# A change to a kernel

A Trainium2 kernel in Tile. Each change is traced through the code before it is run; then its result is given, and at the end why.

## The inputs

From the reference program:

~~~python
D_MODEL = 1024
BATCH = 1
SEQ = 256
DEPTH = 2
GRID_W = 64
CTX_LEN = 256
F_GROUPS = 4
F_GROUP_DIM = 128
F_WIDTH = F_GROUPS * F_GROUP_DIM
DN_HEADS = 4
DN_HEAD_DIM = 128
DN_WIDTH = DN_HEADS * DN_HEAD_DIM
DN_CONV = 5
DN_CHUNK = 64
DA_HEADS = 4
DA_QK_DIM = 64
DA_V_DIM = 2 * DA_QK_DIM
DA_QK_WIDTH = DA_HEADS * 2 * DA_QK_DIM
DA_WIDTH = DA_HEADS * DA_V_DIM
Q_BLOCK = 128
ROPE_THETA = 10000.0
D_FF = 4 * D_MODEL
N_BRANCH = 3
NORM_EPS = 1e-6
IN_SPLITS = (F_WIDTH, 3 * DN_WIDTH, DN_WIDTH, 4 * DN_HEADS, DA_QK_WIDTH, DA_QK_WIDTH, DA_WIDTH, N_BRANCH * D_MODEL)
D_IN = sum(IN_SPLITS)
kernel_name = 'hybrid_fourier_deltanet_diffattn_dit'
_drawn_inputs = setup_inputs
def setup_inputs(seed: int = 0) -> dict:
    key = jax.random.key(seed)
    ks = jax.random.split(key, 24)
    f32 = jnp.float32
    def dense(k, shape, fan_in, gain=1.0):
        return jax.random.normal(k, shape, f32) * (gain * fan_in ** -0.5)
    def gain_vec(k, shape):
        return 1.0 + 0.02 * jax.random.normal(k, shape, f32)
    dt = jnp.exp(jax.random.uniform(ks[11], (DEPTH, 2, DN_HEADS), f32, math.log(1e-3), math.log(1e-1)))
    return {
        'x': jax.random.normal(ks[0], (BATCH, SEQ, D_MODEL), f32),
        'c': jax.random.normal(ks[1], (BATCH, D_MODEL), f32),
        'ctx': jax.random.normal(ks[2], (BATCH, CTX_LEN, D_MODEL), f32),
        'c_ctx': jax.random.normal(ks[3], (D_MODEL,), f32),
        'norm1': gain_vec(ks[4], (DEPTH, D_MODEL)),
        'norm2': gain_vec(ks[5], (DEPTH, D_MODEL)),
        'w_ada': dense(ks[6], (DEPTH, D_MODEL, 6 * D_MODEL), D_MODEL, 0.5),
        'b_ada': 0.02 * jax.random.normal(ks[7], (DEPTH, 6 * D_MODEL), f32),
        'w_in': dense(ks[8], (DEPTH, D_MODEL, D_IN), D_MODEL),
        'conv_w': dense(ks[9], (DEPTH, DN_CONV, 3 * DN_WIDTH), DN_CONV),
        'a_log': jnp.log(jax.random.uniform(ks[10], (DEPTH, 2, DN_HEADS), f32, 1.0, 16.0)),
        'dt_bias': dt + jnp.log(-jnp.expm1(-dt)),
        'dn_gain': gain_vec(ks[12], (DEPTH, DN_HEAD_DIM)),
        'lam_vecs': 0.1 * jax.random.normal(ks[13], (DEPTH, 4, DA_QK_DIM), f32),
        'da_gain': gain_vec(ks[14], (DEPTH, DA_V_DIM)),
        'w_f': dense(ks[15], (DEPTH, F_WIDTH, D_MODEL), F_WIDTH),
        'w_dn': dense(ks[16], (DEPTH, DN_WIDTH, D_MODEL), DN_WIDTH),
        'w_da': dense(ks[17], (DEPTH, DA_WIDTH, D_MODEL), DA_WIDTH),
        'w_o': dense(ks[18], (DEPTH, D_MODEL, D_MODEL), D_MODEL),
        'w_mlp1': dense(ks[19], (DEPTH, D_MODEL, D_FF), D_MODEL),
        'w_mlp2': dense(ks[20], (DEPTH, D_FF, D_MODEL), D_FF),
        'final_norm': gain_vec(ks[21], (D_MODEL,)),
    }
def setup_inputs(seed=0):
    import zlib
    import numpy as np
    out = dict(_drawn_inputs(seed))
    spreads = {}
    factors = {'norm1': 8.0,
     'norm2': 4.398,
     'dn_gain': 8.0,
     'lam_vecs': 8.0,
     'da_gain': 64.0,
     'final_norm': 7.695}
    for name, (base, spread) in spreads.items():
        noise = np.random.default_rng([zlib.crc32(name.encode()), seed]).standard_normal(out[name].shape)
        drawn = base * np.exp(spread * noise) if base else spread * noise
        out[name] = __import__('jax').numpy.asarray(drawn.astype(out[name].dtype))
    for name, factor in factors.items():
        out[name] = (out[name] * factor).astype(out[name].dtype)
    return out
~~~

## The kernel

This version passes the check below. Parts that the changes do not touch are left out, as marked.

~~~python
import bisect
import math
from contextlib import ExitStack, contextmanager
from functools import partial
import numpy as np
import concourse.bass as bass
import concourse.tile as tile
from concourse import mybir
F32 = mybir.dt.float32
F32R = mybir.dt.float32r
F16 = mybir.dt.float16
I32 = mybir.dt.int32
AF = mybir.ActivationFunctionType
ALU = mybir.AluOpType
AX = mybir.AxisListType
P = 128
D = 1024
KT = 8
L = 256
T = 512
DEPTH = 2
HEADS = 4
EPS = 1e-6
GRID_W = 64
BIG = -(2.0 ** 100)
LAM_INIT = [0.8 - 0.6 * math.exp(-0.3 * l) for l in range(DEPTH)]
NLVL = 7
NC = L // 2 + 1
LAT = ((1.2, 1.0), (0.6, 0.6))
POST = (5.0, 4.0)
GATE = (1.0, 9.0)
CORE = (2.4, 0.8, 0.6, 5.0)
NRM = (1.4, 3.0)
EARLY = 3
TAKE = [2] * 11 + [1, 1, 0, 0, 0]
NP = 3
MV = [4, 2, 2, 0, 0, 0, 0, 0]
KO = [0, 1, 2, 5, 6, 7, 3, 4]
JOIN = [0, 0, 0, 1, 2, 7]
LN2 = math.log(2.0)
FWD = (2, 3, 0, 1)
BWD = (3, 2, 1, 0)
C_DN, C_U, C_DA, C_Z, C_GF, C_PF, C_GA, C_PA, C_GD, C_PD, C_WO, C_M1, C_M2 = (
    0, 12, 16, 28, 32, 40, 44, 52, 56, 64, 68, 76, 108)
N_CHUNK = 140
K_ID, K_NOT, K_TRI, K_STRI, K_COS, K_SIN, K_CC = 0, 128, 256, 512, 768, 1024, 1280
K_KEEP = 512
K_END = 1536
S_BADA = 0
S_N1 = S_BADA + DEPTH * 48
S_N2 = S_N1 + DEPTH * 8
S_FN = S_N2 + DEPTH * 8
S_DNG = S_FN + 8
S_DAG = S_DNG + DEPTH
S_CONV = S_DAG + DEPTH
S_END = S_CONV + DEPTH * 60
R_AL = 0
R_DT = R_AL + DEPTH * 8
R_LAM = R_DT + DEPTH * 8
R_END = R_LAM + DEPTH * 256
def constants():
# ... lines 62 to 82 left out
    k[:, K_COS:K_COS + L] = np.tile(np.cos(ang), (4, 1))
# ... lines 84 to 91 left out
def rope_order():
    order = []
    for h in range(HEADS):
        for m in range(2):
            for half in range(2):
                for axis in range(2):
                    b = h * P + m * 64 + axis * 32 + half * 16
                    order += list(range(b, b + 16))
    return np.array(order)
def bcast(ap, n):
    return ap.unsqueeze(2).broadcast_to([ap.shape[0], ap.shape[1], n])
SHIFT = ((0, 48), (80, 0))
PAD = {"y": (48, 0), "yd": (40, 104), "a": ((0, 112), (0, 0))}
def pad(pool, w):
    if w:
        pool.tile([P, w], F32, name="pad")
class Weave:
    def __init__(self, tc):
        self.tc, self.pe = tc, tc.nc.tensor
        self.time, self.marks, self.places, self.counts = 0.0, [], [], True
    def account(self, x, passes):
        if self.counts:
            self.time += passes * math.prod(x.shape[1:]) / 2400
            self.marks.append(self.time)
            self.places.append(self.tc.cur_priority)
    def matmul(self, out, a, b, start, stop, behind=None):
        place = self.tc.cur_priority
        if behind is not None:
            self.tc.cur_priority = 0
        ins = self.pe.matmul(out, a, b, start=start, stop=stop)
        if behind is not None:
            self.tc.cur_priority = place
            self.tc.add_manual_dep(ins.ins, behind.ins.name, mybir.DependencyInfo(mybir.DependencyClass.NoSync, mybir.DependencyReason.DATA), reason="behind")
        self.account(b, 4 if b.dtype == F32 else 1)
        return ins
    def transpose(self, out, a, ident):
        self.pe.transpose(out, a, ident)
        self.account(ident, 4)
    @contextmanager
    def chain(self):
        end, self.counts = self.tc.cur_priority, False
        def at(t):
            i = bisect.bisect_left(self.marks, t)
            self.tc.cur_priority = self.places[i] if i < len(self.places) else max(end, self.tc.cur_priority)
        yield at
        self.counts, self.tc.cur_priority = True, max(end, self.tc.cur_priority)
def body(tc, A, dbg=None):
    nc = tc.nc
    weave = Weave(tc)
    V, S, G, PE = nc.vector, nc.scalar, nc.gpsimd, weave
    es = ExitStack()
    def show(name, ap):
        if dbg and name in dbg:
            nc.sync.dma_start(dbg[name], ap)
    cst = es.enter_context(tc.tile_pool(name="cst", bufs=1, reuse_waits="tile"))
    psp = es.enter_context(tc.tile_pool(name="psp", bufs=2, space=bass.MemoryType.PSUM, reuse_waits="tile"))
    hp = es.enter_context(tc.tile_pool(name="hp", bufs=1, reuse_waits="tile"))
    hs = [[], []]
    for t_, at_ in zip(("hh", "hl"), SHIFT):
        t = hp.tile([P, KT * T + max(at_)], F32R, name=t_)
# ... lines 152 to 154 left out
    wp = wx.enter_context(tc.tile_pool(name="wp", bufs=3, reuse_waits="tile"))
    free_banks = ["pg"]
    turn = [0]
    def bank(tag=None):
        if tag is None:
            turn[0] += 1
            tag = free_banks[turn[0] % len(free_banks)]
        return (pap[0] if tag == "pa" else psp).tile([P, 512], F32, tag=tag, name=tag)
    pap, pax = [None], ExitStack()
    def pa_banks(name, bufs):
        pax.close()
        pap[0] = pax.enter_context(tc.tile_pool(name=name, bufs=bufs, space=bass.MemoryType.PSUM))
    pa_banks("pa", 2)
    def abank():
        return bank("pa")
    def abanks():
        return pap[0].tile([P, 2, 512], F32, tag="pa", name="pa")
    def dbank():
        return bank("pd")
    def cbank():
        return bank("pc")
    def raw_tile(src, w=1024):
        r = wp.tile([P, 1024], F32, tag="raw", name="raw", bufs=4)
        nc.sync.dma_start(r[:, :w], src)
        return r[:, :w]
    turn_dn = [0]
    def load_w(l, n, pair=None, eng=V):
        if l == 1 and n < C_U:
            eng = (G, V)[turn_dn[0] % 2]
            turn_dn[0] += 1
        r = raw_tile(A["wck"][l, n])
        if pair is None:
            hi = wp.tile([P, 1024], F32R, tag="whi", name="whi")
            lo = wp.tile([P, 1024], F32R, tag="wlo", name="wlo")
        else:
            hi, lo = pair[:, 0], pair[:, 1]
        S.copy(hi, r)
        eng.tensor_tensor(out=lo, in0=r, in1=hi.bitcast(F32), op=ALU.subtract)
        return hi.rearrange("p (k c) -> p k c", c=P), lo.rearrange("p (k c) -> p k c", c=P)
    def mm3(ps, wh, wl, xh, xl, first, last):
        PE.matmul(ps, wh, xh, start=first, stop=False)
        PE.matmul(ps, wl, xh, start=False, stop=False)
        PE.matmul(ps, wh, xl, start=False, stop=last)
    def gemm(w, X, n, k0=0, kts=KT, t0=0):
        ps = bank()
        for k in range(kts):
            mm3(ps[:, :n], w[0][:, k0 + k], w[1][:, k0 + k], X[0][:, k, t0:t0 + n], X[1][:, k, t0:t0 + n], k == 0, k == kts - 1)
        return ps
    def step_of(jobs, k, t0, n, order=range(KT), X=hs[0]):
        for ps, w, m in jobs:
            mm3(ps[0:m, t0:t0 + n], w[0][:, k], w[1][:, k], X[0][:, k, t0:t0 + n], X[1][:, k, t0:t0 + n], k == order[0], k == order[-1])
    def split(src, hi, lo):
        S.copy(hi, src)
        V.tensor_tensor(out=lo, in0=src, in1=hi.bitcast(F32), op=ALU.subtract)
    cT = cst.tile([P, 8, 2], F32, name="cT")
    nc.sync.dma_start(cT, A["cT"])
    kc = cst.tile([P, K_KEEP], F32, name="kc")
    nc.scalar.dma_start(kc, A["kc"][:, 0:K_KEEP])
    sm = cst.tile([P, S_END], F32, name="sm")
    rows = cst.tile([P, R_LAM], F32, name="rows")
    ident = kc[:, K_ID:K_ID + P]
    one32 = cst.tile([P, P], F32, name="one32")
    V.memset(one32, 1.0)
    oneD = cst.tile([P, P], F32, name="oneD")
    V.memset(oneD, 1.0 / D)
    epsc = cst.tile([P, 1], F32, name="epsc")
    V.memset(epsc, EPS)
    rbias = cst.tile([P, 1], F32, name="rbias")
    V.memset(rbias, 0.5 * LN2 * (127 - 0.043))
    sc_ = cst.tile([P, 8, 2], F32, name="sc_")
# ... lines 225 to 227 left out
    ada = [cst.tile([P, 48, 2], F32, name=f"ada{l}") for l in range(DEPTH)]
    dram = es.enter_context(tc.tile_pool(name="dram", bufs=1, space=bass.MemoryType.DRAM))
    crow = dram.tile([2, 1024], F32, name="crow")
    def cond_rows(pool):
        cb = pool.tile([P, 2, 1024], F32, name="cb")
        nc.gpsimd.dma_start(cb, crow.partition_broadcast(P))
        return cb
    class Rows:
        def __init__(self, rows, cb, pool, ahead=1, ring=None):
            self.rows, self.cb, self.pool, self.ahead, self.ring = list(rows), cb, pool, ahead, ring
            self.held = []
        def fill(self, ahead=None):
            while self.rows and len(self.held) < (ahead or self.ahead):
                l, n, m = self.rows.pop(0)
                if self.ring is None:
                    r = raw_tile(A["wt"][l, n])
                else:
                    r = self.ring[:, len(self.rows) % 2]
                    nc.sync.dma_start(r, A["wt"][l, n])
                self.held.append((l, n, m, r))
        def step(self, k=1):
            for _ in range(k):
                self.fill()
                if not self.held:
                    return
                l, n, m, r = self.held.pop(0)
                for v in range(m):
                    junk = self.pool.tile([P, 1024], F16, tag="junk", name="junk")
                    V.tensor_tensor_reduce(out=junk, in0=r, in1=self.cb[:, v], scale=0.5, scalar=0.0, op0=ALU.mult, op1=ALU.add,
                                           accum_out=ada[l][:, n, v:v + 1])
    def ada_bias(l, a, b):
        V.tensor_tensor(out=ada[l][:, a:b], in0=ada[l][:, a:b], in1=bcast(sm[:, S_BADA + 48 * l + a:S_BADA + 48 * l + b], 2), op=ALU.add)
    def lambdas(pool):
        raw = wp.tile([P, 1024], F32, tag="raw", name="raw", bufs=4)
# ... lines 262 to 264 left out
        for l in range(DEPTH):
            lj = ljs[:, l]
            le = pool.tile([P, 2], F32, name=f"le{l}")
# ... lines 268 to 273 left out
    nlams = [cst.tile([P, 1], F32, name=f"nlam{l}") for l in range(DEPTH)]
    id16 = cst.tile([P, P], F16, name="id16")
    idr = cst.tile([P, P], F32R, name="idr")
    strir = cst.tile([P, 2, P], F32R, name="strir")
    negr = cst.tile([P, 2, P], F32R, name="negr")
    lvl = cst.tile([P, NLVL, 2, P // 2], F16, name="lvl")
    tri = [kc[:, K_TRI + d * P:K_TRI + (d + 1) * P] for d in range(2)]
    def masks():
        G.tensor_copy(id16, ident)
        G.tensor_copy(idr, ident)
        r = raw_tile(A["kc"][:, K_STRI:K_STRI + 256], 256)
        S.copy(strir, r.rearrange("p (a b) -> p a b", a=2))
        lvf = lvl.rearrange("p a b c -> p (a b c)")
        for i, (a, b) in enumerate(((0, NLVL * 128), (NLVL * 128, NLVL * 128 + 256))):
            r = raw_tile(A["lv"][:, a:b], b - a)
            S.copy(negr.rearrange("p a b -> p (a b)") if i == 1 else lvf[:, a:b], r)
    def rsqrt_small(x, pool, nm, bufs=2):
        w = x.shape[1]
        y, e, p_ = (pool.tile([P, 16], F32, tag=nm + c, name=nm + c, bufs=bufs)[:, :w] for c in "yep")
        S.activation(y, x.bitcast(I32), AF.Exp, scale=-0.5 * LN2 / 2 ** 23, bias=rbias)
        V.tensor_tensor(out=e, in0=y, in1=y, op=ALU.mult)
        V.tensor_tensor(out=e, in0=e, in1=x, op=ALU.mult)
        V.tensor_scalar(out=e, in0=e, scalar1=-1.0, scalar2=1.0, op0=ALU.mult, op1=ALU.add)
        V.tensor_scalar(out=p_, in0=e, scalar1=0.31282382, scalar2=0.37521049, op0=ALU.mult, op1=ALU.add)
        V.tensor_tensor(out=p_, in0=p_, in1=e, op=ALU.mult)
        V.scalar_tensor_tensor(out=p_, in0=p_, scalar=0.5, in1=e, op0=ALU.add, op1=ALU.mult)
        V.scalar_tensor_tensor(out=y, in0=p_, scalar=1.0, in1=y, op0=ALU.add, op1=ALU.mult)
        return y
    def norm_rows(ps, rs, pool, pr=None, later=None):
        w = len(ps)
        x = pool.tile([P, 4], F32, tag="nx", name="nx", bufs=2)[:, :w]
        for t in range(w):
            V.tensor_scalar(out=x[:, t:t + 1], in0=ps[t], scalar1=EPS, scalar2=None, op0=ALU.add)
        y = rsqrt_small(x, pool, "rn")
        pr = bank() if pr is None else pr
        if later:
            later()
        for t in range(w):
            d = pool.tile([P, P], F32, tag="nd", name="nd", bufs=2)
            V.tensor_scalar(out=d, in0=one32, scalar1=y[:, t:t + 1], scalar2=None, op0=ALU.mult)
            PE.matmul(pr[:, t * P:(t + 1) * P], d, ident, start=True, stop=True)
        for i, r in enumerate(rs):
            S.copy(r, pr[:, i * L:(i + 1) * L])
    def square_sums(src, acc, pool, tag="sj"):
        for i in range(src.shape[1]):
            j = pool.tile([P, P], F16, tag=tag, name=tag)
            S.activation(j, src[:, i], AF.Square, accum_out=acc[:, i:i + 1])
    class Tiles:
        def __init__(self, t, m):
            self.t, self.m = t, m
        def __getitem__(self, i):
            return self.t[i[1] // self.m][(slice(None), i[1] % self.m) + tuple(i[2:])]
    class Norm:
        def __init__(self, x, r, pool):
            self.x, self.r, self.pool = x, r, pool
            self.acc = [pool.tile([P, L], F32, name=f"acc{s}") for s in range(len(x))]
            self.rest = {}
        def add(self, s, k):
            if k == 0:
                S.activation(self.acc[s], self.x[s][:, 0], AF.Square)
                return
            q = self.pool.tile([P, L], F32, tag="sq", name="sq", bufs=2)
            S.activation(q, self.x[s][:, k], AF.Square)
            if k < KT - 1:
                G.tensor_tensor(out=self.acc[s], in0=self.acc[s], in1=q, op=ALU.add)
                return
            self.rest[s] = weave.time, q, bank(), bank()
        def finish(self, s):
            t0, q, ps, pr = self.rest[s]
            with weave.chain() as at:
                at(t0 + NRM[0])
                for t in range(2):
                    for i, a in enumerate((self.acc[s], q)):
                        PE.matmul(ps[:, t:t + 1], a[:, t * P:(t + 1) * P], oneD[:, 0:1], start=i == 0, stop=i == 1)
                norm_rows([ps[:, t:t + 1] for t in range(2)], [self.r[s]], self.pool, pr, lambda: at(t0 + NRM[0] + NRM[1]))
    def mod_gain(l, gain, base, a, k0=0, k1=KT):
        V.scalar_tensor_tensor(out=a[:, k0:k1], in0=ada[l][:, base + 8 + k0:base + 8 + k1], scalar=1.0,
                               in1=bcast(sm[:, gain + 8 * l + k0:gain + 8 * l + k1], 2), op0=ALU.add, op1=ALU.mult)
    def modulate(l, x, r, a, base, s, k, pool, eng=V):
        sl = slice(s * L, (s + 1) * L)
        t = pool.tile([P, L], F32, tag="mt", name="mt", bufs=3)
        hi, lo = hs[l][0][:, k, sl], hs[l][1][:, k, sl]
        gain, shift = a[:, k, s:s + 1], ada[l][:, base + k, s:s + 1]
        V.scalar_tensor_tensor(out=t, in0=x[s][:, k], scalar=gain, in1=r[s], op0=ALU.mult, op1=ALU.mult)
        S.activation(hi, t, AF.Identity, bias=shift)
        if eng is V:
            V.scalar_tensor_tensor(out=lo, in0=t, scalar=shift, in1=hi.bitcast(F32), op0=ALU.add, op1=ALU.subtract)
        else:
            S.activation(t, t, AF.Identity, bias=shift)
            eng.tensor_tensor(out=lo, in0=t, in1=hi.bitcast(F32), op=ALU.subtract)
    def mixer(l, last, front):
        n = L if last else T
        nseq = 1 if last else 2
        lam_init = LAM_INIT[l]
        H = hs[l]
        ex = ExitStack()
        mx_ = ExitStack()
        mp = mx_.enter_context(tc.tile_pool(name="mp", bufs=1, reuse_waits="tile"))
        dx = ExitStack()
        dp = dx.enter_context(tc.tile_pool(name="dp", bufs=1, reuse_waits="tile"))
# ... lines 374 to 377 left out
        def job(key, w, tag, rows=P):
            pre[key] = bank(tag)
            return pre[key], w, rows
        def product(key, c, m, eng=V):
            return pre.pop(key) if key in pre else gemm(load_w(l, c, None, eng), H, m)
        def gate_weights():
            w = raw_tile(A["wab"][l].rearrange("p a b -> p (a b)"), 128).rearrange("p (a b) -> p a b", b=16)
            wab = [wp.tile([P, 8, 16], F32R, tag=f"wab{i}", name=f"wab{i}", bufs=1) for i in range(2)]
            split(w, wab[0], wab[1])
            return wab
        def dn_gates():
            ps = pre.pop("gates")
            ab = dp.tile([16, T], F32, tag="vn", name="ab", bufs=1 + last)
            S.copy(ab, ps[0:16, :])
            pc = dbank()
            pt = pc[:, 256:512]
            for t in range(4):
                PE.transpose(pt[:, 16 * t:16 * t + 16], ab[:, t * P:(t + 1) * P], ident[0:16, 0:16])
            raw = mp.tile([P, 2, 2, 4, 4], F32, name="abt")
            for d, order in enumerate((FWD, BWD)):
                for s, t in enumerate(order):
                    V.tensor_copy(raw[:, :, d, s, :], pt[:, 16 * t:16 * t + 16].rearrange("p (k d h) -> p k d h", k=2, d=2)[:, :, d, :])
            t0 = weave.time
            def rest():
                with weave.chain() as at:
                    at(t0 + GATE[0])
                    mk = lambda nm, dt=F32: mp.tile([P, 2, 4, 4], dt, name=nm)
# ... lines 405 to 423 left out
                    al = mp.tile([P, 8], F32, name="al")
# ... lines 425 to 435 left out
                    for d in range(2):
                        gd = g[:, d].rearrange("p a b -> p (a b)")
                        PE.matmul(pc[:, 16 * d:16 * d + 16], tri[d], gd, start=True, stop=True)
                        for i, x_ in enumerate((ghr, glr)):
                            PE.matmul(pc[:, 32 + 16 * d:48 + 16 * d], strir[:, d], x_[:, d].rearrange("p a b -> p (a b)"), start=i == 0, stop=i == 1)
                        PE.matmul(pc[:, 64 + 16 * d:80 + 16 * d], one32, gd, start=True, stop=True)
                    ee = mp.tile([P, 3, 2, 4, 4], F32, name="ee")
                    S.activation(ee.rearrange("p a d s h -> p (a d s h)"), pc[:, 0:96], AF.Exp)
                    neg = mk("neg")
                    V.tensor_scalar(out=neg, in0=ee[:, 0], scalar1=-1.0, scalar2=None, op0=ALU.mult)
# ... lines 446 to 449 left out
                    show(f"beta{l}", beta)
            return rest
        nt = n // P
        ssq = mp.tile([P, HEADS, nt], F32, name="ssq")
        rD = mp.tile([P, HEADS, nt], F32, name="rD")
        def dn_pair(p):
            q2 = dp.tile([P, 2, n], F32, tag="q2", name="q2")
            k2 = dp.tile([P, 2, T], F32, tag="k2", name="k2")
            ktm = dp.tile([P, 4, 2, P], F32, tag="ktm", name="ktm")
            vtm = dp.tile([P, 4, 2, P], F32, tag="vtm", name="vtm")
            due, now, started = [], [0.0], []
            def flush(t, least=-1):
                while due and (due[0][0] <= t or min(x_[1] for x_ in due) <= least):
                    now[0], i, fn = due.pop(0)
                    with weave.chain() as at:
                        at(now[0])
                        fn()
            def later(dt, fn):
                due.append((weave.time + dt, len(started), fn))
                due.sort(key=lambda x_: x_[0])
            def finish(hh_, h, kind, m, dst):
                pt = cbank()
                for t in range(m // P):
                    PE.transpose(pt[:, t * P:(t + 1) * P], dst[:, t * P:(t + 1) * P], ident)
                pt3 = pt.rearrange("p (t c) -> p t c", c=P)[:, :m // P]
                if kind == 0:
                    square_sums(pt3, ssq[:, h], mp)
                elif kind == 1:
                    ssk = mp.tile([P, 4], F32, tag="ssk", name="ssk", bufs=2)
                    square_sums(pt3, ssk, mp)
                    V.tensor_scalar(out=ssk, in0=ssk, scalar1=EPS, scalar2=None, op0=ALU.add)
                    rk = rsqrt_small(ssk, mp, "rk")
                    V.tensor_tensor(out=ktm[:, :, hh_], in0=pt3, in1=bcast(rk, P), op=ALU.mult)
                    due.append((now[0] + POST[1], math.inf, partial(back, hh_)))
                    due.sort(key=lambda x_: x_[0])
                else:
                    S.copy(vtm[:, :, hh_], pt3)
            def back(hh_):
                pb = cbank()
                for t in range(4):
                    PE.transpose(pb[:, t * P:(t + 1) * P], ktm[:, t, hh_], ident)
                S.copy(k2[:, hh_], pb)
            for hh_ in range(2):
                h = 2 * p + hh_
                for kind in range(3):
                    f = 4 * kind + h
                    m = n if kind == 0 else T
                    ps = product(("dn", h, kind), C_DN + f, m)
                    ns = m // L
# ... lines 499 to 501 left out
                    u = dp.tile([P, 2, L + 4], F32, tag="R", name="cu", bufs=1 + last)
# ... lines 503 to 505 left out
                    started.append(f)
                    flush(weave.time, len(started) - 2)
                    y = dp.tile([P, T], F32, tag="vs", name="cy", bufs=cbuf)
                    y3 = y.rearrange("p (s t) -> p s t", t=L)[:, 0:ns]
# ... lines 510 to 513 left out
                    th = dp.tile([P, T], F32, tag="vn", name="cth", bufs=1 + last)
                    S.activation(th[:, :m], y[:, :m], AF.Tanh)
                    dst = q2[:, hh_] if kind == 0 else y
                    V.scalar_tensor_tensor(out=dst[:, :m], in0=th[:, :m], scalar=1.0, in1=y[:, :m], op0=ALU.add, op1=ALU.mult)
                    later(POST[0], partial(finish, hh_, h, kind, m, dst))
                    flush(weave.time)
            show(f"dnk{l}{p}", k2)
            show(f"dnv{l}{p}", vtm)
            def chain(lat):
                flush(math.inf)
                dn_chain(p, q2, k2, ktm, vtm, now[0] + POST[1], lat)
            return chain
        def dn_chain(p, q2, k2, ktm, vtm, since, lat):
            beta, neg, bend, egl = (gates[x_] for x_ in ("beta", "neg", "bend", "egl"))
            weaving = weave.chain()
            at = weaving.__enter__()
            def products(t):
                ps = dbank()
                withq = t < 2 or not last
                for h in range(2):
                    kt_ = k2[:, h, t * P:(t + 1) * P]
# ... lines 535 to 537 left out
                o = dp.tile([P, 4, P], F32, tag="gq", name="gq", bufs=2)
# ... lines 539 to 543 left out
            def quad(nm, dt=F32, bufs=1, w=P):
                return dp.tile([P, 4, w], dt, tag=nm, name=nm, bufs=bufs)
            def every_second(t, w, odd, u=None):
                if u is None:
                    dims = [[512 + (w if not odd else -w), 2], [2 * w, 256 // w], [1, w]]
                else:
                    dims = [[2 * w, 64 // w], [1, w]]
                return bass.AP(t.tensor, t.offset + (u or 0) * P + odd * w, [list(t.ap[0])] + dims)
            def flat(t):
                return t.rearrange("p a b -> p (a b)")
            def b4(ps):
                return ps.rearrange("p (a b) -> p a b", b=P)
# ... lines 556 to 558 left out
            def prepare(steps, t0):
                def at_(t):
                    nonlocal t0
                    t0 += t
                    at(t0)
                def part(t, i):
                    return t.rearrange("p (d s h) b -> p d s h b", d=2, s=2)[:, :, i]
                want = FWD[steps[0]] < 2 or not last
                at_(0)
                gq = {t: products(t) for t in sorted(FWD[s] for s in steps)}
                at_(lat)
                C32, C16 = (dp.tile([P, 8, P], t_, tag=nm, name=nm) for t_, nm in ((F32, "C32"), (F16, "C16")))
# ... lines 571 to 597 left out
                Tm, Um = (dp.tile([P, 8, P], F16, tag=nm, name=nm) for nm in ("Tm", "Um"))
                G.tensor_copy(Tm, id8)
                G.tensor_copy(Um, id8)
                for lv_ in range(NLVL):
# ... lines 602 to 606 left out
                    X = dp.tile([P, 8, 64], F16, tag="X", name="X")
# ... lines 608 to 643 left out
            rq, qq = (mp.tile([P, 2, nt], F32, name=t_) for t_ in ("rq", "qq"))
# ... lines 645 to 648 left out
            def step(s, t0, U32, dec, want):
# ... lines 650 to 653 left out
                R = None
                if state is not None:
                    R = quad("R", F32, 1 + last)
# ... lines 657 to 717 left out
            sso = mp.tile([P, 2, nt], F32, name="sso")
# ... lines 719 to 725 left out
        spill = dram.tile([P, KT, n], F32, name=f"spill{l}")
        early = {}
        def open_gate(cg, i, eng=V):
            ps = product((cg, i), cg + i, n, eng)
            th = mp.tile([P, n], F32, tag="gt", name="gt", bufs=4)
            S.activation(th, ps[:, :n], AF.Tanh, scale=0.5)
            return th
# ... lines 733 to 747 left out
        def fnet():
            fx = ExitStack()
            fp = fx.enter_context(tc.tile_pool(name="fp", bufs=1, reuse_waits="tile"))
            if l == 0:
                lambdas(fp)
            ct = [fp.tile([P, 2 * L], F32R, name=f"ct{i}") for i in range(2)]
            split(raw_tile(A["ct"], 2 * L), ct[0], ct[1])
            ct = [c_.rearrange("p (k c) -> p k c", k=2) for c_ in ct]
            cc = [fp.tile([P, 256], F32R, name=f"cc{i}") for i in range(2)]
            split(raw_tile(A["kc"][:, K_CC:K_CC + 256], 256), cc[0], cc[1])
            nt = n // P
            ps = [bank("pg") if t < 2 else bank("pa") for t in range(nt)]
            for c in range(4):
                w = [w_.rearrange("p k c -> p (k c)") for w_ in load_w(l, C_U + c)]
                for i in range(2):
                    k, cols = 2 * c + i, slice(512 * i, 512 * i + 512)
# ... lines 764 to 766 left out
            u = [fp.tile([P, nt, 512], F32R, name=f"u{i}") for i in range(2)]
# ... lines 768 to 770 left out
            def positions(i):
                pq = bank("pg").rearrange("p (a c) -> p a c", a=2)
                for j, (g, s) in enumerate(units[i:i + 2]):
                    gs = slice(g * P, (g + 1) * P)
                    for k in range(2):
                        mm3(pq[:, j], u[0][:, 2 * s + k, gs], u[1][:, 2 * s + k, gs], ct[0][:, k], ct[1][:, k], k == 0, k == 1)
                return pq
            def channels(i, z):
# ... lines 779 to 781 left out
                y = fp.tile([P, 2, L], F32, tag="y", name="y")
# ... lines 783 to 787 left out
                g = units[i][0]
                hi, lo = (t[:, g:g + 2] if last else t[:, g].rearrange("p (a c) -> p a c", a=2) for t in yb)
                split(y, hi, lo)
            pq = positions(0)
            for i in range(0, len(units), 2):
                z = [fp.tile([P, 2, L], F32R, tag=f"z{j}", name=f"z{j}") for j in range(2)]
# ... lines 794 to 798 left out
        def attention_pool():
            ap_ = ax.enter_context(tc.tile_pool(name="ap", bufs=1, side="right", reuse_waits="tile"))
            gain = ap_.tile([P, 1], F32, name="dag")
            V.tensor_scalar(out=gain, in0=sm[:, S_DAG + l:S_DAG + l + 1], scalar1=1.0 - lam_init, scalar2=None, op0=ALU.mult)
            cs_ = ap_.tile([P, 2, L], F32, name="cossin")
            nc.scalar.dma_start(cs_.rearrange("p a b -> p (a b)"), A["kc"][:, K_COS:K_COS + 2 * L])
            return ap_, gain, cs_[:, 0], cs_[:, 1]
        vals = {}
        def values(h, ap_):
            w = [load_w(l, C_DA + 8 + h + i) for i in range(2)]
            w = [[x_.rearrange("p k c -> p (k c)").rearrange("p (k c) -> p k c", c=256) for x_ in w_] for w_ in w]
            vt = ap_.tile([P, 4, 256], F32, tag="vt", name="vt")
            ps = [bank(), bank()]
            for i in range(2):
                for k in range(KT):
# ... lines 814 to 821 left out
        def scores(h, ap_, gain, cos, sin):
            q = ap_.tile([P, n], F32, tag="q", name="q", bufs=2)
            km = ap_.tile([P, T], F32, tag="km", name="km", bufs=2)
            for kind, (dst, m_) in enumerate(((q, n), (km, T))):
                ps = gemm(load_w(l, C_DA + 4 * kind + h), H, m_)
                sw = ap_.tile([P, L], F32, tag="sw", name="sw")
                for b in range(0, P, 32):
# ... lines 829 to 833 left out
                V.tensor_tensor(out=dst[:, 0:L], in0=dst[:, 0:L], in1=sw, op=ALU.add)
            return q, km, weave.time
        def attention(h, qk, ap_, gain, cos, sin):
            q, km, t0 = qk
            vt = vals[h]
            t0 = max(t0 + CORE[3], core_end[0])
            weaving = weave.chain()
            at = weaving.__enter__()
            od = ap_.tile([P, nt, P], F32, tag="od", name="od")
            rz0 = ap_.tile([P, 2, 4], F32, tag="rz0", name="rz0", bufs=2)
            for ts in ((0,), (1,), (2, 3))[:2 if last else 3]:
                ng = len(ts)
                nk, wt = 4 // ng, 512 // ng
                k0, tsl = 0 if ng == 1 else L, slice(ts[0], ts[0] + ng)
                at(t0)
                ps = abanks()
# ... lines 850 to 854 left out
                mx, z = (ap_.tile([P, 4], F32, tag=t_, name=t_, bufs=2)[:, :2 * ng] for t_ in ("mx", "zz"))
                pe = ap_.tile([P, 2, 512], F32, tag="pe", name="pe", bufs=1 + last)
# ... lines 857 to 872 left out
                aT = ap_.tile([P, 4, P], F32, tag="aT", name="aT")
# ... lines 874 to 881 left out
            sso = ap_.tile([P, 4], F32, tag="sso", name="sso", bufs=2)[:, :nt]
# ... lines 883 to 900 left out
        ax = ExitStack()
        free_banks[:] = ["pg"]
        front(mp, dp, job, gate_weights)
        show(f"h{l}", H[0].bitcast(F32))
        yp = ex.enter_context(tc.tile_pool(name="yp", bufs=1, side="right", reuse_waits="tile"))
        yb = [yp.tile([P, 4, n], F32R, name=t_) for t_ in ("yh", "yl")]
        pad(yp, PAD["y"][l])
        conv = mp.tile([P, 12, 5], F32, name="conv")
# ... lines 909 to 911 left out
        oD = mp.tile([P, nt, HEADS, P], F32, tag="oD", name="oD")
# ... lines 913 to 915 left out
        def side():
            k = take.pop(0)
            if k:
                aw.step(k)
        free_banks[:] = ["pg", "pa"]
        chain = dn_pair(0)
        gates_rest()
        free_banks[:] = ["pg"]
        fnet()
        pa_banks(f"pa{l}", 1)
        show(f"mixed{l}", yb[0].bitcast(F32))
        at_ = attention_pool()
# ... lines 928 to 942 left out
        gain = mp.tile([P, 1], F32, name="dng")
        V.tensor_scalar(out=gain, in0=sm[:, S_DNG + l:S_DNG + l + 1], scalar1=0.5, scalar2=None, op0=ALU.mult)
        zs = []
        for h in range(HEADS):
            ps = gemm(load_w(l, C_Z + h), H, n)
            th = at_[0].tile([P, n], F32, tag=("zs", "zs", "q", "km")[h], name="zs", bufs=2)
            S.activation(th, ps[:, :n], AF.Tanh, scale=0.5)
# ... lines 950 to 953 left out
        tp = ex.enter_context(tc.tile_pool(name="tp", bufs=1, reuse_waits="tile"))
        pad(tp, PAD["yd"][l])
        yd = [tp.tile([P, 4, n], F32R, name=t_) for t_ in ("ydh", "ydl")]
        for h in range(HEADS):
            on = tp.tile([P, nt, P], F32, tag="on", name="on", bufs=2)
# ... lines 959 to 964 left out
        M = tp.tile([P, KT, n], F32, name="merged")
# ... lines 966 to 969 left out
        def merge(eng):
            return lambda j, th: eng.tensor_tensor(out=M[:, j], in0=M[:, j], in1=th, op=ALU.add)
# ... lines 972 to 979 left out
        mx_.close()
        free_banks[:] = ["pg", "pa", "pg", "pc", "pd"]
    def accumulate(l, c0, X, x, scale, resid, norm, side):
        n = len(x) * L
        head = KT if norm is None or len(x) == 1 else KT - 3
        def add(ps, s, j):
            V.scalar_tensor_tensor(out=x[s][:, j], in0=ps, scalar=scale(j, s), in1=resid(j, s), op0=ALU.mult, op1=ALU.add)
            if norm:
                norm.add(s, j)
        for j in range(head):
            ps = gemm(load_w(l, c0 + j), X, n)
            for s in range(len(x)):
                add(ps[:, s * L:(s + 1) * L], s, j)
            side()
        ws = [load_w(l, c0 + j) for j in range(head, KT)]
        for s in range(len(x)):
            for w, j in zip(ws, range(head, KT)):
                add(gemm(w, X, L, t0=s * L)[:, :L], s, j)
            if norm and s == 1:
                norm.finish(0)
    class Gained:
        def __init__(self, l, x, norm, pool):
            self.x, self.norm, self.pool = x, norm, pool
            self.a = pool.tile([P, 8, 2], F32, name="ma")
            mod_gain(l, S_N2, 24, self.a)
            self.h = [pool.tile([P, KT, L + 2], F32R, name=t_) for t_ in ("gh", "gl")]
            shift = ada[l][:, 24:32, 0:1].broadcast_to([P, KT, 2])
            S.copy(self.h[0][:, :, L:L + 2], shift)
            V.tensor_tensor(out=self.h[1][:, :, L:L + 2], in0=shift, in1=self.h[0][:, :, L:L + 2].bitcast(F32), op=ALU.subtract)
        def add(self, s, k):
            t = self.pool.tile([P, L], F32, tag="mt", name="mt", bufs=3)
            V.tensor_scalar(out=t, in0=self.x[s][:, k], scalar1=self.a[:, k, 0:1], scalar2=None, op0=ALU.mult)
            split(t, self.h[0][:, k, 0:L], self.h[1][:, k, 0:L])
            self.norm.add(s, k)
    def mlp(l, x, r, pool, side, norm, norm2, gained=None):
        n = len(x) * L
        jobs = [(bank(), load_w(l, C_M1 + j), P) for j in range(2)]
        if gained:
            H, m = gained.h, L + 2
            for k in range(KT):
                step_of(jobs, k, 0, m, X=H)
            gained.norm.finish(0)
        else:
            H, m = hs[l], n
            ma = pool.tile([P, 8, 2], F32, name="ma")
            mod_gain(l, S_N2, 24, ma)
            for s in range(2):
                for k in range(KT):
                    modulate(l, x, r, ma, 24, s, k, pool)
                    step_of(jobs, k, s * L, L)
                if s == 0:
                    norm2.finish(1)
        for q in range(4):
            a = []
            for i in range(2):
                if q == 0:
                    pad(pool, PAD["a"][l][i])
                a.append(pool.tile([P, KT, n], F32R, tag=f"a{i}", name=f"a{i}", bufs=2))
            for j in range(KT):
                ps = jobs.pop(0)[0] if jobs else gemm(load_w(l, C_M1 + 8 * q + j), H, m)
                t = pool.tile([P, n], F32, tag="mr", name="mr", bufs=2)
                if gained:
                    c = pool.tile([P, 1], F32, tag="mc", name="mc", bufs=2)
                    S.copy(c, ps[:, L:L + 1])
                    V.tensor_tensor(out=t, in0=ps[:, :L], in1=r[0], op=ALU.mult)
                    S.activation(t, t, AF.Relu, bias=c)
                else:
                    S.activation(t, ps[:, :n], AF.Relu)
                V.tensor_tensor(out=t, in0=t, in1=t, op=ALU.mult)
                split(t, a[0][:, j], a[1][:, j])
                side()
            accumulate(l, C_M2 + 8 * q, a, x, lambda j, s: ada[l][:, 40 + j, s:s + 1], lambda j, s: x[s][:, j], norm if q == 3 else None, side)
    def front0(mp, dp, job, gate_weights):
        fx = ExitStack()
        st = fx.enter_context(tc.tile_pool(name="st", bufs=1, reuse_waits="tile"))
        pair = lambda pool, tag, dt=F32R: pool.tile([P, 2, 1024], dt, tag=tag, name=tag)
        crw = pair(mp, "oD", F32)[0:1].rearrange("p a b -> p (a b)")
        nc.sync.dma_start(crw, A["cr"])
        cb = st.tile([P, 2, 1024], F32, name="cb")
        ring = pair(st, "wv", F32)
        aw = Rows([(0, i, 2) for k in range(KT - NP) for i in (k, 8 + k)], cb, st, 2, ring)
        x0 = [[dp.tile([P, 4, L], F32, tag=t_, name="x0") for t_ in ts] for ts in (("q2", "k2"), ("ktm", "vtm"))]
# ... lines 1062 to 1066 left out
        for v in range(2):
            for i in range(2):
                ps = bank(("pd", "pa")[v])
                PE.matmul(ps, one32[0:1], crw[:, v * 1024 + i * 512:v * 1024 + i * 512 + 512], start=True, stop=True)
                dst = cb[:, v, i * 512:(i + 1) * 512]
# ... lines 1072 to 1077 left out
        r_ = [st.tile([P, L], F32, name=f"r{s}") for s in range(2)]
        def wide():
            return st.tile([P, 1024], F32, tag="sq", name="sq", bufs=3)
        def add(out, a, b):
            V.tensor_tensor(out=out, in0=a, in1=b, op=ALU.add)
        W = 128 * NP
        pa = [bank("pd") for _ in range(2)]
        mv = [0]
        def matvec(m):
            for _ in range(m):
                k = mv[0]
                if k < KT:
                    for i in range(2):
                        r = mp.tile([P, 512], F32, tag="gt", name="wn", bufs=4)[:, :W]
                        nc.sync.dma_start(r, A["wn"][k][:, i * W:(i + 1) * W])
                        PE.matmul(pa[i][0:2, :W], cT[:, k], r, start=k == 0, stop=k == KT - 1)
                    mv[0] += 1
            if mv[0] == KT:
                mv[0] += 1
                pt = bank("pc")
                for i in range(2):
                    arow = mp.tile([P, 512], F32, tag="gt", name="arow", bufs=4)[0:2, :W]
                    S.copy(arow, pa[i][0:2, :W])
                    for n in range(NP):
                        c = 2 * (NP * i + n)
                        PE.transpose(pt[:, c:c + 2], arow[:, n * P:(n + 1) * P], ident[0:2, 0:2])
                    n = 8 * i + KT - NP
                    V.tensor_tensor(out=ada[0][:, n:n + NP], in0=pt[:, 2 * NP * i:2 * NP * (i + 1)].rearrange("p (a b) -> p a b", b=2),
                                    in1=bcast(sm[:, S_BADA + n:S_BADA + n + NP], 2), op=ALU.add)
        sums = bank()
        for s in range(2):
            tot = st.tile([P, L], F32, tag="mt", name="tot", bufs=3)
            for i in range(2):
# ... lines 1111 to 1113 left out
                if i == 0:
                    add(tot, q[:, 0:L], q[:, L:512])
                else:
                    add(q[:, 0:L], q[:, 0:L], q[:, L:512])
                    add(tot, tot, q[:, 0:L])
# ... lines 1119 to 1126 left out
        ma = st.tile([P, 8, 2], F32, name="ma")
        jobs, late = [], [lambda: job("gates", gate_weights(), "pc", 16),
                          lambda: job(("dn", 0, 0), load_w(0, C_DN, None, G), "pg"),
                          lambda: job(("dn", 0, 1), load_w(0, C_DN + 4, None, G), "pg"),
                          lambda: job((C_GF, 1), load_w(0, C_GF + 1, pair(st, "wu"), G), "pa"),
                          lambda: job((C_GF, 0), load_w(0, C_GF, pair(mp, "oD"), G), "pa"),
                          lambda: job(("dn", 0, 2), load_w(0, C_DN + 8, pair(st, "wv"), G), "pd")]
        for i, k in enumerate(KO):
            while late and JOIN[len(jobs)] <= i:
                jobs.append(late.pop(0)())
                for k_ in KO[:i]:
                    step_of(jobs[-1:], k_, 0, T, KO)
            matvec(MV[i])
            if 0 < k < KT - NP:
# ... lines 1141 to 1144 left out
            for s in range(2):
                modulate(0, xv, r_, ma, 0, s, k, st, G)
            step_of(jobs, k, 0, T, KO)
        masks()
        fx.close()
    mixer(0, False, front0)
    xp = es.enter_context(tc.tile_pool(name="xp", bufs=1, side="right", reuse_waits="tile"))
    x1 = [xp.tile([P, KT, L], F32, name="x1l")]
    cp = tc.tile_pool(name="cp", bufs=1, side="right", reuse_waits="tile")
    cp_ = cp.__enter__()
    x1.append(cp_.tile([P, KT, L], F32, name="x1c"))
    r1 = [cp_.tile([P, L], F32, name=f"r1{s}") for s in range(2)]
    def half_gate(l, pool):
        h = pool.tile([P, 8, 2], F32, name="g1h")
        V.tensor_scalar(out=h, in0=ada[l][:, 16:24], scalar1=0.5, scalar2=None, op0=ALU.mult)
        return lambda j, s: h[:, j, s:s + 1]
    with tc.tile_pool(name="ml0", bufs=1, reuse_waits="tile") as ml0:
        ada_bias(0, 16, 40)
        res = ml0.tile([P, KT, T], F32, tag="a0", name="res", bufs=2)
        cb = cond_rows(ml0)
        for s in range(2):
            nc.gpsimd.dma_start(res[:, :, s * L:(s + 1) * L], A["xin"][s])
        r2 = [ml0.tile([P, L], F32, name=f"r2{s}") for s in range(2)]
        aw0 = Rows([(0, i, 2) for i in range(40, 43)], cb, ml0)
        take0 = [0, 0, 1, 1, 1]
        def side0():
            aw0.step(take0.pop(0))
        norm2 = Norm(x1, r2, ml0)
        accumulate(0, C_WO, hs[0], x1, half_gate(0, ml0), lambda j, s: res[:, j, s * L:(s + 1) * L], norm2, side0)
        assert not aw0.rows and not aw0.held
        ada_bias(0, 40, 43)
        for s in range(2):
            show(f"xm0{s}", x1[s])
        order = [(0, i, 2) for i in range(43, 48)]
        order += [r for k in range(16) for r in ((1, k, 2), (1, 16 + 2 * k, 1), (1, 17 + 2 * k, 1))]
        aw1 = Rows(order, cb, ml0)
        slots = [0]
        def side():
            slots[0] += 1
            if slots[0] in (3, 4, 5, 6, 7, 8)[:5] or slots[0] > 8 and slots[0] % 16:
                aw1.step()
            if slots[0] == 8:
                ada_bias(0, 43, 48)
        G.memset(ada[1], 0.0)
        norm1 = Norm(x1, r1, cp_)
        mlp(0, x1, r2, ml0, side, norm1, norm2)
        assert not aw1.rows and not aw1.held
        ada_bias(1, 0, 48)
    for s in range(2):
        show(f"x0{s}", x1[s])
    def front1(mp, dp, job, gate_weights):
        ma = cp_.tile([P, 8, 2], F32, name="ma")
        mod_gain(1, S_N1, 0, ma)
        jobs = [job("gates", gate_weights(), "pc", 16)]
        jobs += [job(("dn", 0, i), load_w(1, C_DN + 4 * i), t_) for i, t_ in ((1, "pg"), (2, "pd"))]
        for s in range(2):
            for k in range(KT):
                modulate(1, x1, r1, ma, 0, s, k, cp_)
                step_of(jobs, k, s * L, L, X=hs[1])
            if s == 0:
                norm1.finish(1)
        cp.__exit__(None, None, None)
    mixer(1, True, front1)
    with tc.tile_pool(name="ml1", bufs=1, reuse_waits="tile") as ml1:
        x2 = x1[0:1]
        r2, r3 = ([ml1.tile([P, L], F32, name=f"{nm}")] for nm in ("r2", "r3"))
        gained = Gained(1, x2, Norm(x2, r2, ml1), ml1)
        accumulate(1, C_WO, hs[1], x2, half_gate(1, ml1), lambda j, s: x2[0][:, j], gained, lambda: None)
        show("xm10", x2[0])
        norm3 = Norm(x2, r3, ml1)
        mlp(1, x2, r2, ml1, lambda: None, norm3, None, gained)
        norm3.finish(0)
        o = ml1.tile([P, KT, L], F32, name="o")
# ... lines 1218 to 1224 left out
def pack(w):
    k, n = w.shape
    return w.reshape(k // P, P, n // P, P).transpose(2, 1, 0, 3).reshape(n // P, P, k)
def pack_pair(w):
    a = pack(w)
    n = a.shape[0]
    return a.reshape(n // 2, 2, P, 512).transpose(0, 2, 1, 3).reshape(n // 2, P, 1024)
def columns(v):
    return v.reshape(-1, P).T
def arrange(I):
# ... lines 1235 to 1238 left out
    for l in range(DEPTH):
# ... lines 1240 to 1251 left out
        wck[l, C_WO:C_WO + 8] = pack(I["w_o"][l])
        wck[l, C_M1:C_M1 + 32] = pack(I["w_mlp1"][l])
        for q in range(4):
            wck[l, C_M2 + 8 * q:C_M2 + 8 * q + 8] = pack(I["w_mlp2"][l][q * 1024:(q + 1) * 1024])
# ... lines 1256 to 1258 left out
    for l in range(DEPTH):
        sm[:, S_BADA + 48 * l:S_BADA + 48 * (l + 1)] = columns(I["b_ada"][l])
        sm[:, S_N1 + 8 * l:S_N1 + 8 * l + 8] = columns(I["norm1"][l])
        sm[:, S_N2 + 8 * l:S_N2 + 8 * l + 8] = columns(I["norm2"][l])
        sm[:, S_DNG + l] = I["dn_gain"][l]
        sm[:, S_DAG + l] = I["da_gain"][l]
# ... lines 1265 to 1279 left out
def kernel(**inputs):
    import concourse.bacc as bacc
    from concourse.bass_utils import run_bass_kernel_spmd
    I = {k: np.asarray(v) for k, v in inputs.items()}
    arrays = arrange(I)
    nc = bacc.Bacc("TRN2", target_bir_lowering=False, num_devices=1)
    A = {k: nc.dram_tensor(f"in_{k}", v.shape, mybir.dt.from_np(v.dtype), kind="ExternalInput").ap() for k, v in arrays.items()}
    A["out"] = nc.dram_tensor("out_x", (P, KT, L), F32, kind="ExternalOutput").ap()
# ... lines 1288 to 1293 left out
~~~

## The check

Each version is built for the chip and then run in the instruction-level simulator with its race detector on. The run must end, and the outputs must be finite and agree with the reference within bounds. A version can fail by a data race, a semaphore race, a deadlock, NaN or inf, wrong values, a read of memory that it has not written, or a refusal by the build. The simulator fills memory that was never written with NaN and refuses most reads of bytes that still belong to an earlier tile. Tile gives a tile its slot at its first write; tiles of one tag take their slots in the order in which the code first writes them, while other ready work may be reordered; a deadlock over slots is found when the kernel is built.

## Change 1, to the kernel above

~~~diff
--- before.py
+++ after.py
@@ -187,7 +187,7 @@
             hi = wp.tile([P, 1024], F32R, tag="whi", name="whi")
             lo = wp.tile([P, 1024], F32R, tag="wlo", name="wlo")
         else:
-            hi, lo = pair[:, 0], pair[:, 1]
+            hi, lo = pair if isinstance(pair, tuple) else (pair[:, 0], pair[:, 1])
         S.copy(hi, r)
         eng.tensor_tensor(out=lo, in0=r, in1=hi.bitcast(F32), op=ALU.subtract)
         return hi.rearrange("p (k c) -> p k c", c=P), lo.rearrange("p (k c) -> p k c", c=P)
@@ -324,8 +324,8 @@
         def __getitem__(self, i):
             return self.t[i[1] // self.m][(slice(None), i[1] % self.m) + tuple(i[2:])]
     class Norm:
-        def __init__(self, x, r, pool):
-            self.x, self.r, self.pool = x, r, pool
+        def __init__(self, x, r, pool, tags=(None, None)):
+            self.x, self.r, self.pool, self.tags = x, r, pool, tags
             self.acc = [pool.tile([P, L], F32, name=f"acc{s}") for s in range(len(x))]
             self.rest = {}
         def add(self, s, k):
@@ -337,7 +337,7 @@
             if k < KT - 1:
                 G.tensor_tensor(out=self.acc[s], in0=self.acc[s], in1=q, op=ALU.add)
                 return
-            self.rest[s] = weave.time, q, bank(), bank()
+            self.rest[s] = weave.time, q, *(bank(t_) for t_ in self.tags)
         def finish(self, s):
             t0, q, ps, pr = self.rest[s]
             with weave.chain() as at:
@@ -1013,7 +1013,10 @@
             self.norm.add(s, k)
     def mlp(l, x, r, pool, side, norm, norm2, gained=None):
         n = len(x) * L
-        jobs = [(bank(), load_w(l, C_M1 + j), P) for j in range(2)]
+        jobs = [(bank(None if gained else "pg"), load_w(l, C_M1 + j), P) for j in range(2)]
+        if not gained:
+            w = pool.tile([P, KT, n], F32R, tag="a1", name="wm", bufs=2).rearrange("p (a b) c -> p a (b c)", a=4)
+            jobs += [(bank("pa"), load_w(l, C_M1 + 2 + i, (w[:, 2 * i], w[:, 2 * i + 1])), P) for i in range(2)]
         if gained:
             H, m = gained.h, L + 2
             for k in range(KT):
@@ -1169,7 +1172,7 @@
         take0 = [0, 0, 1, 1, 1]
         def side0():
             aw0.step(take0.pop(0))
-        norm2 = Norm(x1, r2, ml0)
+        norm2 = Norm(x1, r2, ml0, ("pc", "pd"))
         accumulate(0, C_WO, hs[0], x1, half_gate(0, ml0), lambda j, s: res[:, j, s * L:(s + 1) * L], norm2, side0)
         assert not aw0.rows and not aw0.held
         ada_bias(0, 40, 43)
~~~

### Trace

1. The hunks, in order.
- `load_w`: `pair` may now be a tuple `(hi, lo)`. Touches only the choice of destination.
- `Norm.__init__`: new argument `tags`, default `(None, None)`.
- `Norm.add`: the banks `ps`, `pr` come from `bank(t_)`.
- `mlp`: in layer 0 jobs 0 and 1 take tag "pg". A new SBUF tile `wm` of tag "a1" (`bufs=2`) in `ml0` holds weights for jobs 2 and 3, which take tag "pa".
- `norm2` gets the tags `("pc", "pd")`.

2. Defaults. `bank(None)` takes the `if tag is None` branch, the same as `bank()`, and the generator runs twice in order. `norm1`, `norm3` and the `Gained` norm keep their calls. Layer 1 has `gained` set, so it calls `bank(None)` and skips the new block. The callers in `front0` pass tiles from `pair(...)`, which take `(pair[:, 0], pair[:, 1])`.

3. Shape of `w`. In layer 0, `n = 2 * 256 = 512`, so the tile is `[128, 8, 512]` F32R, 16384 bytes a partition. With `a=4`, `b=2`, `(b c)` is 1024 contiguous elements, giving `[128, 4, 1024]`. For i=0, hi is `w[:, 0]` and lo is `w[:, 1]`. For i=1, hi is `w[:, 2]` and lo is `w[:, 3]`. The four ranges are disjoint and inside the tile. Each is written whole by `S.copy(hi, r)` or `eng.tensor_tensor(out=lo, ...)` with `eng=V` before `step_of` reads it. Both writers are SBUF to SBUF into F32R, the dtype of "whi" and "wlo".

4. Weight indices. Jobs 0 to 3 hold chunks `C_M1 + 0..3` = 76..79. In the q loop, `jobs.pop(0)[0] if jobs else gemm(load_w(l, C_M1 + 8 * q + j), H, m)` gives jobs 0 to 3 at q=0, j=0..3. At j=4 the list is empty and chunk 80 loads. The last trip, q=3, j=7, loads 107, one below `C_M2` = 108. Each chunk meets its own j, and `side()` still runs once per j.

5. Accumulation flags. `step_of(jobs, k, s * L, L)` writes columns 0:256 for s=0 with start at k=0 and stop at k=7, then 256:512 for s=1. Does the second start spoil the first half? The Trainium skill, "PSUM — Partial Sum Buffer", states that a first matmul clears the written-bits of the bank and leaves the data. The s=0 group is complete by then and nothing adds to it again. Each job has a bank to itself, so no two groups are open in one bank.

6. Slots of SBUF tag "a1". `wm` has the size of the `a1` tiles, `[P, KT, n]` F32R, so the tag does not grow. First writes go `wm`, a1(q0), a1(q1), a1(q2), a1(q3). `wm` takes one slot and a1(q0) the other at j=0. a1(q1) needs `wm` released, whose last reader is `step_of` at s=1, k=7, before the q loop. a1(q2) needs a1(q0), last read in `accumulate` of q=0. Every wait points backwards in program order. `pad(pool, PAD["a"][0][1])` still makes its own "pad" tile, so the pool total stays.

7. How many "pa" banks exist when `mlp(0, ...)` runs? `psp` has `bufs=2` and tags pg, pc, pd, which is 6 banks. The first pool, `pa_banks("pa", 2)`, has two one-bank slots. Inside `mixer`, after `fnet()`, comes `pa_banks(f"pa{l}", 1)`: one slot, sized by `abanks()` to `[P, 2, 512]`, two banks, total 8. If that pool were still current, job 2 would hold the only slot until its Relu at q=0, j=2. Job 3's first matmul at s=0, k=0 could not start. The Relu at j=2 itself reads only job 2's bank, but a one-slot pool is the place a build deadlock would come from. The rest of `mixer` is partly left out (lines 928–942, 950–953, 959–964, 966–969, 972–979), and no further `pa_banks` call is printed.

8. Resolving the count against the passing code. `mixer(1, ...)` reaches `fnet` before its own `pa_banks(f"pa{l}", 1)`. There `n = L`, `nt = 2`, and `bank("pg") if t < 2 else bank("pa")` takes no "pa" tile, so this line does not settle the count. The pool name `f"pa{l}"` shows one pool per layer for attention. The end of `mixer` sets `free_banks[:] = ["pg", "pa", "pg", "pc", "pd"]`, which works with either count. The last printed value is therefore 1, and the one-slot case has to be followed through.

9. One-slot case. Job 2's bank is first written at s=0, k=0, and job 3's directly after in code. Job 3 waits for job 2's release, which needs job 2's 48 matmuls and `S.activation(t, ps[:, :n], AF.Relu)` at j=2. What do those need? They need `w[:, 0:2]`, `hs[0]` from `modulate`, `r2[1]` from `norm2.finish(1)` (pc, pd), and an "mr" slot after j=0 and j=1. Those two trips need pg jobs 0 and 1, `split` into a0(q0) and a1(q0), and `side()`. a0(q0) shares its tag with `res`, `bufs=2`, and has a free slot. a1(q0) has the slot beside `wm`. None of these reads job 3's bank. Ready work may be reordered, so the scheduler can leave job 3's matmuls until job 2 is evacuated. Their inputs, `w[:, 2:4]` and `hs[0]`, stay valid: `wm` is released only after these reads, and `hs[0]` is not rewritten in the q loop. a1(q1) waits for `wm`, and comes after j=3 of q=0. So step 7's suspicion does not close a cycle on data or slots. With two slots both jobs start at once.

10. Rotating banks around the jobs. In `accumulate(0, C_WO, ...)`, `head = 5`. Norm banks for s=0 (pc, pd) are first written in `norm.finish(0)`, after the s=1 gemms. Those for s=1 are first written in `norm2.finish(1)`. A gemm that rotated onto pc or pd is released by its `add`, which is earlier in the code. During the job phase pg holds jobs 0 and 1 (2 of 2), while finish(1) uses pc and pd and passes `pr` to `norm_rows`, so no further `bank()` is called. The gemms from j=4 on take pg or pa after the Relus of j=0..3.

11. Weight rings. "whi" and "wlo" have 3 slots, and still only jobs 0 and 1 use them. "raw" has 4 slots, and each is freed by its copy and subtract. The new copies on ScalarE wait for their DMA and the free "a1" slot, and the subtracts on VectorE also for those copies.

12. Shifted rotation. Layer 0 drops 4 norm turns, 2 job turns and 2 gemm turns, so `turn[0]` moves by 8, which is 3 modulo 5. `norm1` at q=3 takes banks at rotated places: calls run 3 gemms, ps, pr, 3 gemms, ps, pr. Only the s=1 pair lives on into `front1`, where jobs take pc, pg, pd once each. Two consecutive entries of the five-entry cycle can be pg then pg never (pd, pg, pa, pg, pc), so each tag carries at most one norm bank plus one job, within two slots, and `front1` takes no pa. Layer 1's `mlp` shifts too: its two jobs and the `Gained` pair are four near-consecutive turns, at most two pg and one pa.

13. Weighing. Indices, shapes, flags and first writes close in steps 3 to 6, and Tile orders the new reads. The riskiest new access is job 3's first matmul into "pa", whose slot count rests on lines left out. It is closed by the Relu at j=2, which does not depend on job 3. A build deadlock there or from the shifted rotation is the remaining risk. The forecast is a pass.

Verdict before the run: it passes the check (chance of passing: 70 in 100).

### Result

The version passed the check. It also gave the right result on a Trainium2 chip.

## Why change 1 passed

A near version deadlocked:

~~~text
DeadlockException: Deadlock detected!
Tile whi_6658 (needed by I-6660, InstTensorCopy from kernel.py::191) is waiting for a slot of tag 'whi' (without tag= or offset=, a tile's tag is its name) of pool 'wp' (bufs=3); all of that tag's slots are held by whi_6274, whi_6281, whi_6616.
Tile pg_6240 (needed by I-6426, InstMatmult from kernel.py::121) is waiting for a slot of tag 'pg' (without tag= or offset=, a tile's tag is its name) of pool 'psp' (bufs=2); all of that tag's slots are held by pg_6278, pg_6291.
[cut]
~~~

From that version to this one:

~~~diff
--- before.py
+++ after.py
@@ -325,6 +325,6 @@
             return self.t[i[1] // self.m][(slice(None), i[1] % self.m) + tuple(i[2:])]
     class Norm:
-        def __init__(self, x, r, pool):
-            self.x, self.r, self.pool = x, r, pool
+        def __init__(self, x, r, pool, tags=(None, None)):
+            self.x, self.r, self.pool, self.tags = x, r, pool, tags
             self.acc = [pool.tile([P, L], F32, name=f"acc{s}") for s in range(len(x))]
             self.rest = {}
@@ -338,5 +338,5 @@
                 G.tensor_tensor(out=self.acc[s], in0=self.acc[s], in1=q, op=ALU.add)
                 return
-            self.rest[s] = weave.time, q, bank(), bank()
+            self.rest[s] = weave.time, q, *(bank(t_) for t_ in self.tags)
         def finish(self, s):
             t0, q, ps, pr = self.rest[s]
@@ -1014,8 +1014,8 @@
     def mlp(l, x, r, pool, side, norm, norm2, gained=None):
         n = len(x) * L
-        jobs = [(bank(), load_w(l, C_M1 + j), P) for j in range(2)]
+        jobs = [(bank(None if gained else "pg"), load_w(l, C_M1 + j), P) for j in range(2)]
         if not gained:
             w = pool.tile([P, KT, n], F32R, tag="a1", name="wm", bufs=2).rearrange("p (a b) c -> p a (b c)", a=4)
-            jobs += [(bank(), load_w(l, C_M1 + 2 + i, (w[:, 2 * i], w[:, 2 * i + 1])), P) for i in range(2)]
+            jobs += [(bank("pa"), load_w(l, C_M1 + 2 + i, (w[:, 2 * i], w[:, 2 * i + 1])), P) for i in range(2)]
         if gained:
             H, m = gained.h, L + 2
@@ -1173,5 +1173,5 @@
         def side0():
             aw0.step(take0.pop(0))
-        norm2 = Norm(x1, r2, ml0)
+        norm2 = Norm(x1, r2, ml0, ("pc", "pd"))
         accumulate(0, C_WO, hs[0], x1, half_gate(0, ml0), lambda j, s: res[:, j, s * L:(s + 1) * L], norm2, side0)
         assert not aw0.rows and not aw0.held
~~~

The weak place is the PSUM slot count while layer 0's jobs are open. A job keeps its bank until its Relu, which needs its s=1 matmuls, hence `r2[1]`, hence `norm2.finish(1)`, where the s=1 norm banks are first written. The rule, from the message and the check's description: a tile gets its slot at first write, and "pg" has `bufs=2`.

`Norm(x1, r2, ml0, ("pc", "pd"))`, `bank(None if gained else "pg")` and `bank("pa")` keep the norm off the jobs' tags.

In the near version the s=1 `ps`, `pr` and four jobs take six consecutive turns of `["pg", "pa", "pg", "pc", "pd"]`. The sixth repeats the first, so three are "pg" when `ps` is. The message fits: `pg_6240`, needed by a matmul, waits on `pg_6278` and `pg_6291`. Likely these are `ps` and jobs 1 and 3, as `pg_6278` falls between `whi_6274` and `whi_6281`. The jobs wait for the norm, the norm for their slot. The "whi" wait likely follows, since jobs 0 and 1 hold two of three slots.

The original kernel has the same `bank(), bank()`, protected by having two jobs: four consecutive turns hold at most two "pg". Either pin alone: not run.

The trace in hindsight. Step 10 decided it: "pg" holds jobs 0 and 1 while `finish(1)` uses pc and pd.

One sentence of step 10 is false: "The gemms from j=4 on take pg or pa". `gemm` calls `bank()`, which rotates over all five entries, pc and pd included.

Steps 7 to 9 rested on left-out lines for the "pa" slot count, and step 9 on the scheduler deferring job 3. The pass shows no deadlock there or from step 12's shift of 8 turns; the count itself stays unknown. Step 13 ranked "pa" as the riskiest, while the printed part of the near version's message names "pg" and "whi".

To carry over. When a change keeps more PSUM accumulators open across a phase, count per tag every tile that must be live together, including tiles created earlier but first written inside that phase, against the tag's `bufs`. Where tags come from a rotating list, run the rotation for every starting position.
